# A change to a kernel

A Trainium2 kernel in raw Bass. Each change is traced through the code before it is run; then its result is given, and at the end why.

## The inputs

From the reference program:

~~~python
D_MODEL = 1024
BATCH = 1
SEQ = 256
DEPTH = 2
HEAD_DIM = 64
HEADS_PER_GROUP = 8
DILATION_GROUPS = ((128, 1), (512, 4), (2048, 16))
N_GROUPS = len(DILATION_GROUPS)
N_ATTN_HEADS = N_GROUPS * HEADS_PER_GROUP
QKV_WIDTH = N_ATTN_HEADS * HEAD_DIM
ATTN_OUT = HEADS_PER_GROUP * HEAD_DIM
CONV_WIDTH = D_MODEL
CONV_K = 3
D_FF = ((8 * D_MODEL // 3) + 127) // 128 * 128
IN_WIDTH = 3 * QKV_WIDTH + 3 * CONV_WIDTH + 2 * D_MODEL
NUM_BUCKETS = 32
MAX_DISTANCE = 2048
BLOCK = 128
N_SUB = 3
EPS = 1e-6
NEG_INF = -1e30
MLSTM_INNER = 2 * D_MODEL
MLSTM_HEADS = 4
MLSTM_HEAD_DIM = MLSTM_INNER // MLSTM_HEADS
MLSTM_CONV = 4
QKV_BLOCK = 4
MLSTM_CHUNK = 128
S5_GROUP = 16
S5_GROUPS = D_MODEL // S5_GROUP
S5_STATE = 64
S5_CHUNK = 128
DT_MIN = 0.001
DT_MAX = 0.1
D_FF_2 = 2816
N_EXPERTS = 8
TOP_K = 2
N_EVEN = (DEPTH + 1) // 2
N_ODD = DEPTH // 2
DEEPNORM_ALPHA = (2 * DEPTH) ** 0.25
DEEPNORM_BETA = (8 * DEPTH) ** -0.25
LN_EPS = 1e-5
_drawn_inputs = setup_inputs
def setup_inputs(seed=0):
    out = dict(first_inputs(seed))
    for name, value in second_inputs(seed + 1).items():
        if name != "x":
            out[name + "_2"] = value
    return out
def setup_inputs(seed=0):
    import zlib
    import numpy as np
    out = dict(_drawn_inputs(seed))
    spreads = {}
    factors = {'ada_b_2': 3.736,
     'ln_mix_g_2': 3.49,
     'ln_mix_b_2': 3.45,
     'ln_ffn_g_2': 3.708,
     'ln_ffn_b_2': 3.578,
     'mlstm_conv_b_2': 8.0,
     'mlstm_norm_w_2': 8.0,
     'mlstm_skip_2': 8.0,
     's5_lambda_re_2': 64.0,
     's5_lambda_im_2': 64.0,
     's5_b_re_2': 64.0,
     's5_b_im_2': 62.944,
     's5_c_re_2': 41.848,
     's5_c_im_2': 59.536,
     's5_log_dt_2': 60.096,
     's5_b_glu_2': 8.0}
    for name, (base, spread) in spreads.items():
        noise = np.random.default_rng([zlib.crc32(name.encode()), seed]).standard_normal(out[name].shape)
        drawn = base * np.exp(spread * noise) if base else spread * noise
        out[name] = __import__('jax').numpy.asarray(drawn.astype(out[name].dtype))
    for name, factor in factors.items():
        out[name] = (out[name] * factor).astype(out[name].dtype)
    return out
~~~

## The kernel

This version passes the check below. Parts that the changes do not touch are left out, as marked.

~~~python
from contextlib import ExitStack
import numpy as np
import concourse.bass as bass
from concourse import mybir
F32 = mybir.dt.float32
U32 = mybir.dt.uint32
I32 = mybir.dt.int32
ALU = mybir.AluOpType
ACT = mybir.ActivationFunctionType
AX = mybir.AxisListType.X
P = 128
D = 1024
S = 256
DEPTH = 2
DT = D // P
# ... lines 16 to 23 left out
QT = NG * HG * HD // P
VW = NG * HG * HD
MT = 16
# ... lines 27 to 44 left out
SLOTS = 3
# ... lines 46 to 49 left out
class Linear:
    def __init__(self, chunks, groups, width, source, adas=0, **also):
        self.chunks, self.groups, self.width, self.source = chunks, groups, width, source
        self.adas, self.also = adas, also
        self.full, self.free = [0] * LIN, [0] * LIN
        self.at = []
        for j in range(chunks):
            row = []
            for m in range(groups):
                b = (j * groups + m) % LIN
                row.append((b, self.full[b], self.free[b]))
                self.free[b] += 1
                if m < groups - 1:
                    self.full[b] += 1
            self.at.append(row)
            if j == SLOTS - 1:
                self.per_full, self.per_free = list(self.full), list(self.free)
        self.order = [(kind, n) for n in range(max(chunks, adas))
                      for kind, many in (("ada", adas), ("main", chunks)) if n < many]
        both = bool(chunks and adas)
        self.rounds = (min(chunks, adas) if both else max(chunks, adas)) // SLOTS
        self.step = 2 if both else 1
    def counts(self):
        c = {"chunk": self.chunks + self.adas, "of " + self.source: self.chunks, **self.also}
        for b in range(LIN):
            c[f"full{b}"] = self.full[b]
            c[f"free{b}"] = self.free[b]
        if self.adas:
            c["of ada"] = self.adas
        return c
class Rounds:
    def __init__(self, rounds, chunks, depth, source):
# ... lines 82 to 84 left out
        self.at, n = [], 0
        for groups in chunks:
# ... lines 87 to 94 left out
            self.at.append(row)
# ... lines 96 to 102 left out
class Sides:
    def __init__(self, edges, source):
        self.source, self.edges, self.parts = source, edges, len(edges) - 1
    def counts(self):
        return {"chunk": 2 * self.parts, "of " + self.source: 2, **{f"free{b}": 1 for b in range(LIN)}}
# ... lines 108 to 120 left out
def stages():
    up = lambda src, adas=0: Linear(11, 4, 32 * P, src, adas)
    down = lambda src: Linear(4, 2, 44 * P, src)
    norm = with_(uses(b5=1), squares=DT, most_squares=1, root=1, scaled=DT, h=DT)
    ln = with_(uses(b5=1, b6=1), mean=DT, squares=DT, root=1, h=DT)
    ln_after = with_(ln, most_x=1)
    ln_along = with_(ln, x_summed=DT)
    logits = with_(uses(b4=4, b5=4), maxima=1, probs=HG, bias_in=16)
    mix = uses(b4=4, b5=4, b6=1, b7=1)
# ... lines 130 to 136 stand in the diff
        "norm1": norm,
        "qk": Linear(6, 4, 32 * P, "w_qk", 6), "v": Linear(3, 4, 32 * P, "w_v"),
# ... lines 139 to 156 stand in the diff
        "gates": with_(uses(b4=1, b5=1), gate_logs=1, rows=1),
        "rows_t": with_(uses(b4=1, b5=1, b6=1), floor=1, decays=1),
        "scores": uses(b0=1, b1=1, b2=1, b3=1),
        "numer": with_(uses(b0=2, b1=2, b2=2, b3=2, b7=1), mvar=1, mroot=1, hn=1),
        "h_t": with_(uses(b0=2, b1=2, b2=2, b3=2), mh=1),
        "m_out": Linear(4, 2, 32 * P, "m_out"), "ln0": ln_after,
        "up3": up("up_3", 12), "down3": down("down_3"),
        "s5_b": {"s5_dt": 1, "s5_turns": 1, "s5_trig": 1, "s5_lags": 1, "s5_consts": 1, "s5_tables": 1, "s5_waves": 1},
# ... lines 165 to 168 left out
        "glu": Linear(4, 4, 32 * P, "glu"), "ln2": ln_along,
        "router": with_(uses(b4=2, b5=1), top=1, ratio=1, gate=1, picked=1),
# ... lines 171 to 179 left out
class Plan:
    def __init__(self):
        self.stage, self.base, self.period = {}, {}, {}
        total = {}
        for part, times in stages():
            start, run = dict(total), dict(total)
            for name, what in part.items():
                self.stage[name] = what
                self.base[name] = dict(run)
                for k, n in (what.counts() if not isinstance(what, dict) else what).items():
# ... lines 190 to 197 left out
class Place:
    def __init__(self, plan, name, rep=0):
        self.name, self.what, self.rep = name, plan.stage[name], rep
        self.base, self.period = plan.base[name], plan.period[name]
    def of(self, signal, k=0, i=0, per=0):
        n = self.base.get(signal, 0) + k
        for reg, step in ((self.rep, self.period.get(signal, 0)), (i, per)):
            if isinstance(reg, int):
# ... lines 206 to 209 left out
    def slot(self, pos, i=0, step=1):
        n = self.base.get("chunk", 0) + pos
        use = n // SLOTS
        for reg, per in ((self.rep, self.period["chunk"] // SLOTS), (i, step)):
            if isinstance(reg, int):
                use = use + reg * per
            elif per:
                use = reg * per + use
        return n % SLOTS, use
def walk(p, loop, main=None, ada=None):
    lin, do = p.what, {"main": main, "ada": ada}
    first = SLOTS * lin.step * lin.rounds
    if lin.rounds > 1:
        for i in loop(lin.rounds):
            for pos, (kind, n) in enumerate(lin.order[:SLOTS * lin.step]):
                if do[kind]:
                    do[kind](n, i, p.slot(pos, i, lin.step))
    else:
        first = 0
    for pos, (kind, n) in enumerate(lin.order):
        if pos >= first and do[kind]:
            do[kind](n, 0, p.slot(pos))
def loop_on(eng):
    def loop(times):
        with eng.Fori(0, times) as i:
            yield i
    return loop
def at(i, step, k):
    return i * step + k if not isinstance(i, int) else i * step + k
class Steps:
# ... lines 240 to 242 left out
    def one(self):
        self.n += 1
        return 1
    def count(self, but=0):
        n = self.n - but
        for reg, step in self.rounds:
            n = reg * step + n
        return n
    def loop(self, name, times):
        with self.eng.Fori(0, times) as i:
            start = self.n
            self.rounds.append((i, self.periods.get(name, 1)))
            yield i
            self.rounds.pop()
            self.periods[name] = self.n - start
        self.n = start + self.periods[name] * times
def vector_columns():
    cols, n = {}, 0
    for name, k in (("ada_b", DEPTH * 9 * DT), ("ada_b_2", DEPTH * 6 * DT),
# ... lines 262 to 268 left out
        cols[name] = n
        n += k
    return cols, n
VEC, VECS = vector_columns()
def build(nc, dram, out, periods):
    plan = Plan()
    with ExitStack() as ctx:
        sb = lambda name, shape, dt=F32: ctx.enter_context(nc.sbuf_tensor(name, shape, dt))
# ... lines 277 to 284 left out
        vec = sb("vec", [P, VECS])
        ident = sb("ident", [P, P])
        ones = sb("ones", [P, P])
        cond = sb("cond", [P, D])
        lvec = sb("lvec", [P, 6 * DT])
        mod = sb("mod", [P, 6 * DT])
        mod_next = sb("mod_next", [P, 6 * DT])
        ada_acc = sb("ada_acc", [P, 6 * DT])
        mod1 = sb("mod1", [P, 6 * DT])
        gain = sb("gain", [P, DT])
# ... lines 295 to 304 left out
        count = sb("count", [1, NE], I32)
# ... lines 306 to 309 left out
        vcol = lambda name, k=0, n=1: vec[:, VEC[name] + k:VEC[name] + k + n]
        mid, act2 = tiles(0, FT), tiles(FT, 2)
        qk = tiles(0, 2 * QT)
# ... lines 313 to 322 left out
        xm, zs, xc = tiles(0, MT), tiles(16, MT), tiles(32, MT)
# ... lines 324 to 382 left out
        dve_done = sem("dve_done")
        pool_done = sem("pool_done")
        block = ctx.enter_context(nc.Block())
        def place(name, rep=0):
            return Place(plan, name, rep)
# ... lines 388 to 391 left out
        def last_ada(p):
            return p.slot(p.what.order.index(("ada", p.what.adas - 1)))
        def group_end(p, j, m, i, where):
            if m == p.what.groups - 1:
                return chunk_done[where[0]], where[1] + 2
            b, k, _ = p.what.at[j][m]
            return bank_full[b], products(p, b, k, i, 0 if isinstance(i, int) else p.what.per_full[b])
        def round_end(p, c, m, i, after=0):
            n, b, k, _ = p.what.at[c][m]
            if m == len(p.what.at[c]) - 1:
                slot, use = p.slot(c, i)
                return chunk_done[slot], use + after + 2
            return bank_full[b], products(p, b, k + after * p.what.per_full[b], i, p.what.per_full[b])
# ... lines 405 to 408 left out
        def _(sp):
            for dst, src in ((x_tok, dram["x"]), (ident[:, :], dram["ident"]), (vec[:, :], dram["vec"]),
# ... lines 411 to 415 left out
            def stream(p):
                def load(source, width):
                    def chunk(n, i, where):
                        slot, use = where
                        src = dram[source][p.of("of " + source, n, i, SLOTS)]
                        sp.wait_ge(chunk_done[slot], use + 1)
                        sp.dma_start(ring[:, slot, 0:width], src).then_inc(chunk_in[slot], 16)
                    return chunk
                walk(p, loop_on(sp), load(p.what.source, p.what.width), load("ada", 32 * P))
            def stream_rounds(p):
                lin = p.what
                with sp.Fori(0, lin.rounds) as i:
                    src = dram[lin.source][p.of("of " + lin.source, 0, i, 1)]
                    for c, (lo, hi) in enumerate(zip(lin.edges, lin.edges[1:])):
                        slot, use = p.slot(c, i)
                        sp.wait_ge(chunk_done[slot], use + 1)
                        sp.dma_start(ring[:, slot, 0:hi - lo], src[:, lo:hi]).then_inc(chunk_in[slot], 16)
            def stream_sides(p):
                down = p.what
                for side in range(2):
                    src = dram[down.source][p.of("of " + down.source, side)]
                    for part, (lo, hi) in enumerate(zip(down.edges, down.edges[1:])):
                        slot, use = p.slot(side * down.parts + part)
                        sp.wait_ge(chunk_done[slot], use + 1)
                        sp.dma_start(ring[:, slot, 0:(hi - lo) * 512], src[:, lo * 512:hi * 512]).then_inc(chunk_in[slot], 16)
            for part, times in stages():
                names = [n for n in part if not isinstance(plan.stage[n], (dict, Made))]
# ... lines 443 to 460 left out
        def _(pe):
            loop = loop_on(pe)
            def chunk_landed(where):
                slot, use = where
                pe.wait_ge(chunk_in[slot], use * 16 + 16)
                return slot
            def close(ins, p, j, m, slot):
                b = p.what.at[j][m][0]
                if m == p.what.groups - 1:
# ... lines 470 to 472 left out
            def linear(p, moving, ready=None, after=None, reads_k=None):
                lin = p.what
                depth = lin.width // P // lin.groups
                def chunk(j, i, where):
                    slot = chunk_landed(where)
                    for m in range(lin.groups):
                        b, _, k_free = lin.at[j][m]
                        pe.wait_ge(bank_free[b], reads(p, b, k_free, i, 0 if isinstance(i, int) else lin.per_free[b]))
# ... lines 481 to 491 left out
                walk(p, loop, chunk)
            def norm(p):
# ... lines 494 to 498 left out
            def mean(p):
                pe.wait_ge(bank_free[5], reads(p, 5))
                if "most_x" in p.what:
# ... lines 502 to 522 left out
            def ffn(up, down, ready=None, after=None):
                linear(up, lambda k, n: h[:, k, :], ready)
                for b in range(LIN):
                    pe.wait_ge(bank_free[b], reads(down, b))
                linear(down, lambda k, n: mid[:, k, :], after=after)
            def v_product(p):
                for j in range(3):
                    slot = chunk_landed(p.slot(j))
                    for m in range(4):
                        b, _, k_free = p.what.at[j][m]
# ... lines 533 to 539 left out
            def logits(p, g):
                for n in range(HG):
                    b, off, f = 4 + n % 2, HD * (n % 2), g * HG // 2 + n // 2
                    q, k = qk[off:off + HD, f, :], qk[off:off + HD, QT + f, :]
# ... lines 544 to 599 left out
            with pe.Fori(0, DEPTH) as l:
                on = lambda name: place(name, l)
                norm(on("norm0"))
                ffn(on("up0"), on("down0"), on("norm0"))
                norm(on("norm1"))
                linear(on("qk"), lambda k, n: h[:, k, :], on("norm1"))
# ... lines 606 to 610 left out
                linear(on("cb"), lambda k, n: h[:, k, :])
                linear(on("gate_a"), lambda k, n: h[:, k, :])
# ... lines 613 to 622 left out
                linear(on("wo"), lambda k, n: merged[:, k, :])
                norm(on("norm2"))
                ffn(on("up2"), on("down2"), on("norm2"))
            norm(place("final_norm"))
            linear(place("xm"), lambda k, n: h[:, k, :], place("mod3"))
# ... lines 628 to 631 left out
            linear(place("vT"), lambda k, n: xm[:, n, :])
# ... lines 633 to 636 left out
            for t in range(TT):
                for b in range(LIN):
                    m = t * LIN + b
                    pe.wait_ge(bank_free[b], reads(p, b, t))
                    for n in range(4):
                        f = 4 * b + n
                        mm = pe.matmul(bank(b)[:, n * P:(n + 1) * P], xm[:, f, t * P:(t + 1) * P],
# ... lines 644 to 688 left out
            parts = lambda t: ((0, 0),) if t == 0 else ((P, 0), (S, 1))
            pe.wait_ge(bank_free[7], reads(p, 7))
            for n in range(MH):
                for t in range(TT):
                    for q, (c, s_t) in enumerate(parts(t)):
                        mm = pe.matmul(psum[:, 7 * 512 + t * MH + n:7 * 512 + t * MH + n + 1],
                                       score[:, n, c:c + P], ones[:, 0:1], start=(q == 0),
                                       stop=(q == len(parts(t)) - 1))
            mm.then_inc(signal["full7"], 1)
            for n in range(MH):
                for t in range(TT):
                    b, u = (2 * n + t) % LIN, (2 * n + t) // LIN
                    pe.wait_ge(bank_free[b], reads(p, b, u))
                    for q, (c, s_t) in enumerate(parts(t)):
                        mm = pe.matmul(bank(b), score[:, n, c:c + P], mv[:, s_t, n * 512:(n + 1) * 512],
                                       start=(q == 0), stop=(q == len(parts(t)) - 1))
# ... lines 705 to 717 left out
            linear(place("m_out"), lambda k, n: mh[:, k, :])
# ... lines 719 to 733 left out
            def kernels_out():
                p = place("s5_k")
                pe.wait_ge(signal["s5_lags"], place("s5_b").of("s5_lags", 1))
                for b in (4, 7):
# ... lines 738 to 748 left out
                    first = 4 if b == 7 else 0
                    pe.matmul(bank(b).rearrange("p (f c) -> p f c", f=4)[:, :, 0:32], ident[:, :],
                              skip[:, first:first + 4, :], start=False, stop=True).then_inc(bank_full[b], 1)
            ffn(place("up3"), place("down3"), place("ln0"), {2: kernels_out})
# ... lines 753 to 757 left out
            def states_in(q):
                b = 2 * (q % 2)
                pos = q // 2
                slot, use = place("s5_v").slot(1 + pos)
# ... lines 762 to 776 left out
            def lags_out():
                slot, use = place("s5_v").slot(0)
# ... lines 779 to 828 left out
            pe.wait_ge(signal["gate"], p.of("gate", 1))
# ... lines 830 to 843 left out
            def up_rounds(p, gp, width):
                lin = p.what
                columns = ((0, P // 2), (P // 2, P)) if width <= NARROW else ((0, P),)
                with pe.Fori(0, lin.rounds) as i:
                    for c, members in enumerate(lin.at):
                        slot = chunk_landed(p.slot(c, i))
                        for m, (n, b, _, k_free) in enumerate(members):
                            pe.wait_ge(bank_free[b], reads(p, b, k_free, i, lin.per_free[b]))
                            for k in range(lin.depth):
                                if c == 0 and m == 0:
                                    fb, use = gathered(k)
                                    pe.wait_ge(bank_free[fb], reads(gp, fb, use) + 1)
# ... lines 856 to 863 left out
            def expert(e, width):
# ... lines 865 to 875 left out
                for f in range(DT):
                    b, use = gathered(f)
                    pe.wait_ge(bank_free[b], reads(p, b, use))
# ... lines 879 to 884 left out
                down = p.what
                late = plan.stage["upE"].at[-1][-3:]
# ... lines 887 to 889 left out
                for side in range(2):
                    for part, (first, last) in enumerate(zip(down.edges, down.edges[1:])):
                        slot = chunk_landed(p.slot(side * down.parts + part))
                        if side == 0 and part == down.parts - 1:
                            for _, b, _, _ in late:
                                pe.wait_ge(bank_free[b], reads(p, b))
                        for n in reversed(range(lists)):
                            for k in range(first, last):
                                mm = pe.matmul(bank(2 * side + n)[0:slots(n), :],
                                               mid[:, k, n * P:n * P + slots(n)],
                                               ring[:, slot, (k - first) * 512:(k - first + 1) * 512],
# ... lines 901 to 915 left out
            with pe.Fori(0, NE) as e:
                many = pe.value_load(count[0:1, bass.ds(e, 1)], min_val=0, max_val=S)
# ... lines 918 to 933 left out
        def _(act):
            steps = Steps(act, periods["act"])
            def evacuate(p, mine, do):
                lin = p.what
                def chunk(j, i, where):
                    for m in mine:
                        b, _, k = lin.at[j][m]
                        act.wait_ge(*group_end(p, j, m, i, where))
                        do(j, m, i, half(b)).then_inc(bank_free[b], 1)
                walk(p, loop_on(act), chunk)
            def gated(p, func, buf, bias_col=None):
                lin = p.what
                def chunk(j, i, where):
                    for m in (0, 2):
                        b, _, k = lin.at[j][m]
                        act.wait_ge(*group_end(p, j, m, i, where))
                        act.wait_ge(bank_free[b + 1], reads(p, b + 1, k, i, 0 if isinstance(i, int) else lin.per_free[b]))
                        act.activation(buf[:, m // 2, :], half(b), func).then_inc(bank_free[b], 1)
                walk(p, loop_on(act), chunk)
# ... lines 953 to 955 left out
            def norm(p):
# ... lines 957 to 962 left out
                for k in range(DT):
                    act.wait_ge(signal["scaled"], p.of("scaled", k + 1))
                    act.activation(h[:, k, :], h[:, k, :], ACT.Identity, bias=mod[:, k:k + 1]).then_inc(signal["h"], 1)
# ... lines 966 to 990 left out
            act.wait_ge(signal["cond_in"], place("ada0").of("cond_in", 0))
            act.activation(cond[:, :], cond[:, :], ACT.Silu).then_inc(signal["cond_set"], 1)
            for b in range(LIN):
                act.wait_ge(bank_free[b], reads(place("norm0", 0), b))
            for l in steps.loop("layer", DEPTH):
                on = lambda name: place(name, l)
                norm(on("norm0"))
                gated(on("up0"), ACT.Silu, act2)
                norm(on("norm1"))
                evacuate(on("qk"), (0, 2), lambda j, m, i, ps:
                         act.activation(qk[:, at(i, 12, 4 * j + m), :], ps, ACT.Copy))
# ... lines 1002 to 1007 left out
                evacuate(on("gate_a"), range(4), lambda j, m, i, ps:
# ... lines 1009 to 1022 left out
                norm(on("norm2"))
                gated(on("up2"), ACT.Silu, act2)
            norm(place("final_norm"))
            evacuate(place("xm"), (0, 2), lambda j, m, i, ps:
                     act.activation(xm[:, at(i, 12, 4 * j + m), :], ps, ACT.Copy))
            evacuate(place("z"), range(4), lambda j, m, i, ps:
                     act.activation(zs[:, at(i, 12, 4 * j + m), :], ps, ACT.Silu))
            p = place("mconv")
            for f in range(MT):
                act.wait_ge(signal["conv"], p.of("conv", f + 1))
                e = act.activation(xc[:, f, :], xc[:, f, :], ACT.Silu, bias=vcol("mlstm_conv_b_2", f))
# ... lines 1034 to 1059 left out
            gated(place("up3"), ACT.Silu, act2)
# ... lines 1061 to 1063 left out
            act.activation(dt, vcol("s5_log_dt_2", 0, ST), ACT.Exp).then_inc(signal["s5_dt"], 1)
# ... lines 1065 to 1068 left out
            def kernels_in():
                p, kp = place("s5_v"), place("s5_k")
                slot, use = p.slot(0)
                act.wait_ge(chunk_done[slot], use + 1)
# ... lines 1073 to 1076 left out
                for b in (4, 7):
                    act.wait_ge(bank_full[b], products(kp, b))
                    first = 16 if b == 7 else 0
                    for j in range(SB):
                        for q in range(4):
                            e = act.activation(lags[32 * j:32 * j + 32, first + q:first + 16:4, 32 * j:P],
# ... lines 1083 to 1097 left out
            def inputs_in(g):
                p, b = place("s5_v"), 2 * (g % 2)
                slot, use = p.slot(1 + g // 4)
                if g % 4 == 0:
                    act.wait_ge(chunk_done[slot], use + 1)
# ... lines 1103 to 1133 left out
            for j in range(4):
                for m in (0, 2):
                    b, _, k = p.what.at[j][m]
# ... lines 1137 to 1139 left out
                    act.activation(val2[:, m // 2, :], half(b + 1), ACT.Sigmoid,
                                   bias=vcol("s5_b_glu_2", DT + f)).then_inc(bank_free[b + 1], 1)
# ... lines 1142 to 1149 left out
            for e in steps.loop("expert", NE):
# ... lines 1151 to 1156 left out
                lin = p.what
                with act.Fori(0, lin.rounds // 2) as i:
                    for c, members in enumerate(lin.at):
                        for m, (n, b, _, k) in enumerate(members):
                            act.wait_ge(*round_end(p, c, m, i))
                            act.activation(mid[:, at(i, lin.groups, n), :], half(b), ACT.Silu).then_inc(bank_free[b], 1)
                p = place("downE", e)
                for side in range(2):
                    slot, use = p.slot((side + 1) * p.what.parts - 1)
                    act.wait_ge(chunk_done[slot], use + 2)
# ... lines 1167 to 1175 left out
        def _(dve):
            steps = Steps(dve, periods["dve"])
            def loop(p):
                return lambda times: steps.loop(f"{p.name} chunks", times)
            def ada_sums(p):
                def chunk(n, i, where):
                    slot, use = where
                    dve.wait_ge(chunk_in[slot], use * 16 + 16)
                    for m in range(4):
                        c = 4 * n + m
                        col = ada_acc[:, c:c + 1] if isinstance(i, int) else ada_acc[:, bass.ds(i * 12 + c, 1)]
                        w = ring[:, slot, m * D:(m + 1) * D]
                        e = dve.scalar_tensor_tensor(w, w, 1.0, cond[:, :], ALU.mult, ALU.mult, accum_out=col)
                        if m < 3:
# ... lines 1190 to 1201 stand in the diff
                def chunk(j, i, where):
                    for m in mine:
                        dve.wait_ge(*group_end(p, j, m, i, where))
                        do(j, m, i, half(lin.at[j][m][0])).then_inc(bank_free[lin.at[j][m][0]], 1)
                walk(p, loop(p), chunk, sums)
            def gated(p, buf, dst, sums=None):
                lin = p.what
                def chunk(j, i, where):
                    for m in (1, 3):
                        b, _, k = lin.at[j][m]
                        dve.wait_ge(*group_end(p, j, m, i, where))
                        dve.wait_ge(bank_free[b - 1], reads(p, b - 1, lin.at[j][m - 1][2], i, 0 if isinstance(i, int) else lin.per_free[b - 1]) + 1)
                        o = dst[:, at(i, 6, 2 * j + m // 2), :]
                        dve.tensor_tensor(o, buf[:, m // 2, :], half(b), ALU.mult).then_inc(bank_free[b], 1)
                walk(p, loop(p), chunk, sums)
# ... lines 1217 to 1231 left out
            def add_to_x(p, scale, after):
                lin = p.what
                for j in range(lin.chunks):
                    for m in range(lin.groups):
                        f, b = j * lin.groups + m, lin.at[j][m][0]
                        if f > 1 and "most_squares" in after.what:
                            squares_so_far(after, f - 1)
                        elif f > 1:
                            for k in range(LIN):
                                dve.wait_ge(bank_free[k], reads(after, k) - 2 + (k < f) + (k + 4 < f))
                            x_so_far(after, f - 1)
                        dve.wait_ge(*group_end(p, j, m, 0, p.slot(j)))
                        dve.scalar_tensor_tensor(x[:, f, :], half(b), scale[:, f:f + 1], x[:, f, :],
                                                 ALU.mult, ALU.add).then_inc(bank_free[b], 1)
# ... lines 1246 to 1254 left out
            def norm(p, dst, gains):
# ... lines 1256 to 1258 left out
                                             ALU.mult, ALU.mult).then_inc(dve_done, steps.one())
                dve.wait_ge(dve_done, steps.count())
            def norm_mod(p):
                mean_square(p, 5, EPS)
                for k in range(DT):
                    dve.scalar_tensor_tensor(h[:, k, :], x[:, k, :], gain[:, k:k + 1], rms[:, :],
                                             ALU.mult, ALU.mult).then_inc(signal["scaled"], 1)
            def modulate(shift, scale):
# ... lines 1267 to 1281 stand in the diff
                    dve.wait_ge(bank_free[b], reads(p, b))
# ... lines 1283 to 1291 stand in the diff
                dve.wait_ge(bank_full[5], products(p, 5))
                dve.tensor_scalar(rms[:, :], half(5), 1.0 / D, None, ALU.mult).then_inc(bank_free[5], 1)
                dve.wait_ge(bank_free[5], reads(p, 5, 0) + 1)
                for k in range(DT):
                    dve.tensor_tensor(x[:, k, :], x[:, k, :], rms[:, :], ALU.subtract).then_inc(signal["mean"], 1)
                if meanwhile[1]:
                    meanwhile[1]()
                mean_square(p, 6, LN_EPS)
# ... lines 1300 to 1380 left out
            for b in range(LIN):
                dve.wait_ge(bank_full[b], products(p, b))
                dve.tensor_copy(x[:, 2 * b:2 * b + 2, :], bank(b)).then_inc(bank_free[b], 1)
            p = place("bias_rows")
            dve.wait_ge(bank_full[4], products(p, 4))
            dve.tensor_tensor(bias_row[:, 0:383], psum[0:NG * HG, 4 * 512:4 * 512 + 383], off_mask,
                              ALU.add).then_inc(bank_free[4], 1)
            dve.wait_ge(rows_out, 16)
# ... lines 1389 to 1395 stand in the diff
                on = lambda name: place(name, l)
                for b in range(LIN):
                    dve.wait_ge(bank_free[b], reads(on("norm0"), b))
                dve.tensor_copy(lvec[:, 0:3 * DT], vec[:, bass.ds(l * (3 * DT) + VEC["norm_g"], 3 * DT)]).then_inc(dve_done, steps.one())
# ... lines 1400 to 1416 stand in the diff
                gated(on("ccch"), cc2, u_t)
                mix(on("mix0"), 0)
                logits(on("logits1"), 1)
# ... lines 1420 to 1425 stand in the diff
                         dve.tensor_tensor(merged[:, 4 * j + m, :], sig_c[:, 4 * j + m, :], ps, ALU.mult))
                mix(on("mix2"), 2)
                combine(on("combine"), on("mix2"))
                p = on("attn_out")
                for m in range(DT):
                    b = p.what.at[0][m][0]
                    dve.wait_ge(*group_end(p, 0, m, 0, p.slot(0)))
                    dve.tensor_tensor(sig_a[:, m, :], sig_a[:, m, :], half(b), ALU.mult).then_inc(bank_free[b], 1)
# ... lines 1434 to 1459 stand in the diff
                                  None, ALU.mult).then_inc(dve_done, steps.one())
            dve.wait_ge(dve_done, steps.count())
            for lag in range(1, MC):
                for f in range(MT):
                    e = dve.scalar_tensor_tensor(xc[:, f, lag:S], xm[:, f, 0:S - lag],
                                                 vcol("mlstm_conv_w_2", (MC - 1 - lag) * MT + f),
                                                 xc[:, f, lag:S], ALU.mult, ALU.add)
                    if lag == MC - 1:
# ... lines 1468 to 1526 left out
            for f in range(MT):
                dve.tensor_scalar(xc[:, f, :], xc[:, f, :], vcol("mlstm_skip_2", f), None, ALU.mult).then_inc(dve_done, steps.one())
# ... lines 1529 to 1569 left out
            for f in range(MT):
                b, u = (f // 2) % LIN, f // 8
                if f % 2 == 0:
                    dve.wait_ge(bank_full[b], products(p, b, u))
                e = dve.scalar_tensor_tensor(mh[:, f, :], half(b, f % 2), vcol("mlstm_norm_w_2", f),
                                             xc[:, f, :], ALU.mult, ALU.add)
                if f % 2:
                    e.then_inc(bank_free[b], 1)
                else:
                    e.then_inc(dve_done, steps.one())
# ... lines 1580 to 1592 stand in the diff
            lr, li = vcol("s5_lambda_re_2", 0, ST), vcol("s5_lambda_im_2", 0, ST)
            def tt(o, a, b, op):
                dve.tensor_tensor(o, a, b, op).then_inc(dve_done, steps.one())
            def settled():
                dve.wait_ge(dve_done, steps.count())
            def times(out_r, out_i, a_r, a_i, k_r, k_i, first, second):
                kr, ki = (s(k).unsqueeze(2).to_broadcast([P, ST, 32]) for k in (k_r, k_i))
                tt(tmp_a, a_i, ki, ALU.mult)
# ... lines 1601 to 1604 left out
                tt(out_r, out_r, tmp_a, first)
# ... lines 1606 to 1678 left out
            down = place("down3")
            for f in range(DT):
                j, m = f // 2, f % 2
                b = down.what.at[j][m][0]
# ... lines 1683 to 1686 left out
                dve.wait_ge(*group_end(down, j, m, 0, down.slot(j)))
# ... lines 1688 to 1697 left out
            take_second(place("ln1"), 0, 6 * DT)
# ... lines 1699 to 1709 left out
            layer_norm(place("ln1"), vcol("ln_ffn_g_2", 0, DT), vcol("ln_ffn_b_2", 0, DT), (turns_first, turns_second))
            sp5 = place("s5")
            for half_of in range(2):
                for k in range(4 * half_of, 4 * half_of + 4):
                    dve.tensor_scalar(h[:, k, :], x[:, k, :], mod1[:, DT + k:DT + k + 1], mod[:, k:k + 1],
# ... lines 1715 to 1724 left out
            for q in range(4):
# ... lines 1726 to 1729 left out
                if q % 2:
                    slot, use = place("s5_v").slot(1 + q // 2)
                    dve.wait_ge(chunk_done[slot], use + 2)
# ... lines 1733 to 1761 left out
            for j in range(4):
                for m in (0, 2):
                    b, _, k = p.what.at[j][m]
                    f = 2 * j + m // 2
                    dve.wait_ge(*group_end(p, j, m, 0, p.slot(j)))
                    dve.wait_ge(bank_free[b + 1], reads(p, b + 1, p.what.at[j][m + 1][2]) + 1)
                    dve.scalar_tensor_tensor(y_t[:, f, :], half(b), vcol("s5_b_glu_2", f),
# ... lines 1769 to 1774 left out
            layer_norm(place("ln2"), vcol("ln_mix_g_2", DT, DT), vcol("ln_mix_b_2", DT, DT))
# ... lines 1776 to 1780 left out
            gate = small[:, 64:80].rearrange("p (t n) -> p t n", t=TT)
# ... lines 1782 to 1800 left out
            for t in range(TT):
                dve.tensor_scalar(gate[:, t, :], iota8[:, :], idx[:, t, 0:1], small[:, 132 + t:133 + t],
# ... lines 1803 to 1806 left out
            dve.tensor_tensor(gate, gate, gate2, ALU.add).then_inc(dve_done, steps.one())
# ... lines 1808 to 1811 left out
            for t in range(TT):
                e = dve.scalar_tensor_tensor(chosen[:, t * NE:(t + 1) * NE], iota8[:, :], idx[:, t, 0:1], gate2[:, t, :],
                                             ALU.is_equal, ALU.add)
                if t == TT - 1:
                    e.then_inc(signal["gate"], 1)
# ... lines 1817 to 1832 left out
            dve.tensor_copy(listed[:, 0:NE, TT:2 * TT], gate.rearrange("p t e -> p e t")).then_inc(dve_done, steps.one())
# ... lines 1834 to 1851 left out
            for e in steps.loop("expert", NE):
# ... lines 1853 to 1855 left out
                for f in range(1, DT, 2):
                    b, use = gathered(f)
                    dve.wait_ge(bank_full[b], products(p, b, use))
                    dve.tensor_copy(h[:, f, :], half(b)).then_inc(bank_free[b], 1)
                p = place("upE", e)
                lin = p.what
                for i in steps.loop("upE rounds", lin.rounds // 2):
                    for c, members in enumerate(lin.at):
                        for m, (n, b, _, k) in enumerate(members):
                            dve.wait_ge(*round_end(p, c, m, i, lin.rounds // 2))
                            o = mid[:, at(i, lin.groups, n), :]
                            dve.tensor_tensor(o, o, half(b), ALU.mult).then_inc(bank_free[b], 1)
                pick(at(e, 1, 1))
                p = place("downE", e)
                for side in range(2):
                    slot, use = p.slot((side + 1) * p.what.parts - 1)
                    dve.wait_ge(chunk_done[slot], use + 2)
# ... lines 1873 to 1883 left out
            layer_norm(place("ln3"), vcol("ln_ffn_g_2", DT, DT), vcol("ln_ffn_b_2", DT, DT))
# ... lines 1885 to 1890 left out
        def _(pool):
# ... lines 1892 to 1896 left out
            def load_cond(row):
                src = bass.AP(dram["cond"].tensor, row * D, [[0, P], [1, D]])
# ... lines 1899 to 1904 left out
            src = bass.AP(dram["bias_rows"].tensor, P - 1, [[383, NG * HG], [-1, P], [1, S]])
            pool.dma_start(dram["bias_table"], src).then_inc(table_out, 16)
            pool.wait_ge(table_out, 16)
            for l in range(DEPTH):
                for g in range(NG):
                    p = place(f"logits{g}", l)
                    if g:
                        before = place(f"logits{g - 1}", l)
                        pool.wait_ge(bank_free[4], reads(before, 4, 3) + 1)
                        pool.wait_ge(bank_free[5], reads(before, 5, 3) + 1)
                    else:
                        for b in range(LIN):
                            pool.wait_ge(bank_free[b], reads(place("norm1", l), b))
                    src = dram["bias_table"][g * HG:(g + 1) * HG].rearrange("h i j -> i h j")
                    pool.dma_start(bias[:, :, :], src).then_inc(signal["bias_in"], 16)
                slot, use = last_ada(place("qk", l))
                pool.wait_ge(chunk_done[slot], use + 2)
                load_cond(l)
            for b in range(LIN):
                pool.wait_ge(bank_free[b], reads(place("gates"), b))
            pool.dma_start(w_gate_m, dram["m_gates"]).then_inc(mgate_in, 16)
            pool.dma_start(tri, dram["tri"]).then_inc(mgate_in, 16)
            for b in range(LIN):
                pool.wait_ge(bank_free[b], reads(place("ln0"), b))
            for dst, name in ((b_re, "s5_b_re"), (b_im, "s5_b_im"), (c_re, "s5_c_re"), (c_im, "s5_c_im"),
                              (skip[:, :, :], "s5_skip"), (steps_s5[:, :], "steps")):
                pool.dma_start(dst, dram[name]).then_inc(s5_in, 16)
# ... lines 1932 to 1985 left out
        "steps": np.tile(np.arange(1, NB + 1, dtype=np.float32), (P, 1)),
    }
def layout(a):
    qkv = 3 * VW
    cat = lambda parts: np.concatenate(parts, axis=0)
# ... lines 1991 to 1993 left out
    arrays = {
        "x": a["x"].reshape(TT, P, D).transpose(1, 0, 2),
        "vec": np.concatenate([columns(s5_states(name, a[name])) for name in VEC], axis=1),
# ... lines 1997 to 2000 left out
        "up": cat([paired(a["ffn_w_gate"][l, n], a["ffn_w_up"][l, n]) for l in two for n in range(2)]),
        "down": cat([by_tile(a["ffn_w_down"][l, n], 2) for l in two for n in range(2)]),
# ... lines 2003 to 2005 left out
        "w_cb": cat([by_tile(part(l, 0), 4) for l in two]),
        "w_gates": cat([by_tile(part(l, n), 4) for l in two for n in (3, 4)]),
# ... lines 2008 to 2010 left out
        "m_xm": by_tile(a["mlstm_w_in_2"][0][:, 0:MT * P], 4),
        "m_z": by_tile(a["mlstm_w_in_2"][0][:, MT * P:], 4),
# ... lines 2013 to 2016 left out
        "m_out": by_tile(a["mlstm_w_out_2"][0], 2),
# ... lines 2018 to 2052 left out
~~~

## The check

Each version is built for the chip and then run in the instruction-level simulator with its race detector on. The run must end, and the outputs must be finite and agree with the reference within bounds. A version can fail by a data race, a semaphore race, a deadlock, NaN or inf, wrong values, a read of memory that it has not written, or a refusal by the build. The simulator fills memory that was never written with NaN and refuses most reads of bytes that still belong to an earlier tile.

## Change 1, to the kernel above

~~~diff
--- before.py
+++ after.py
@@ -130,7 +130,7 @@
     prologue = {
         "load_x": with_(uses(b0=1, b1=1, b2=1, b3=1), cond_in=16, cond_set=1),
         "bias_rows": uses(b4=1),
-        "ada0": Linear(0, 4, 32 * P, "none", adas=6),
+        "ada0": Linear(0, 4, 32 * P, "none", adas=4),
     }
     layer = {
         "norm0": norm, "up0": up("up", 6), "down0": down("down"),
@@ -139,18 +139,18 @@
         "logits0": logits,
         "ccch": Linear(4, 4, 32 * P, "w_ccch"),
         "mix0": mix, "logits1": logits,
-        "cb": Linear(2, 4, 32 * P, "w_cb"), "gate_a": Linear(2, 4, 32 * P, "w_gates"),
+        "cb": Linear(2, 4, 32 * P, "w_cb"), "gate_a": Linear(2, 4, 32 * P, "w_gates", 2),
         "mix1": mix, "logits2": logits,
         "gate_b": Linear(2, 4, 32 * P, "w_gates"), "conv_out": Linear(2, 4, 32 * P, "w_conv_out"),
         "mix2": mix, "combine": with_(uses(b6=1, b7=1), shift=1, weights=1, mixed=1),
         "attn_out": Linear(1, 8, 32 * P, "w_attn_out", merged=1),
         "wo": Linear(2, 4, 32 * P, "w_o"), "cond": {"cond_in": 16, "cond_set": 1},
-        "norm2": norm, "up2": up("up", 6), "down2": down("down"),
+        "norm2": norm, "up2": up("up", 4), "down2": down("down"),
     }
     second = {
         "final_norm": with_(norm, scaled=0, h=0),
         "mod3": {"h": DT},
-        "xm": Linear(4, 4, 32 * P, "m_xm", 3), "z": Linear(4, 4, 32 * P, "m_z", 3),
+        "xm": Linear(4, 4, 32 * P, "m_xm", 4), "z": Linear(4, 4, 32 * P, "m_z", 4),
         "mconv": {"conv": MT, "xc": 1},
         "q": Linear(1, 16, 16 * P, "m_q"), "k": Linear(1, 16, 16 * P, "m_k"),
         "vT": Linear(1, 16, 16 * P, "m_v"), "vtok": Linear(1, 8, 16 * P, "m_v_again"),
@@ -1190,12 +1190,13 @@
                             e.then_inc(dve_done, steps.one())
                     e.then_inc(chunk_done[slot], 1)
                 return chunk
-            def ada_next(p, col, bias_cols):
-                n = 4 * p.what.adas
+            def ada_next(p, *parts):
                 slot, use = last_ada(p)
                 dve.wait_ge(chunk_done[slot], use + 2)
-                dve.tensor_tensor(mod_next[:, col:col + n], ada_acc[:, 0:n], bias_cols,
-                                  ALU.add).then_inc(dve_done, steps.one())
+                first = 0
+                for to, bias_cols, n in parts:
+                    dve.tensor_tensor(to, ada_acc[:, first:first + n], bias_cols, ALU.add).then_inc(dve_done, steps.one())
+                    first += n
                 dve.wait_ge(dve_done, steps.count())
             def evacuate(p, mine, do, sums=None):
                 lin = p.what
@@ -1267,15 +1268,12 @@
                 for k in range(DT):
                     dve.tensor_scalar(h[:, k, :], x[:, k, :], mod1[:, scale + k:scale + k + 1],
                                       mod[:, shift + k:shift + k + 1], ALU.mult, ALU.add).then_inc(signal["h"], 1)
-            def take_first(p, sub, half_gate):
+            def take_first(p, sub):
                 for b in range(LIN):
                     dve.wait_ge(bank_free[b], reads(p, b))
-                dve.tensor_copy(mod[:, 0:3 * DT], mod_next[:, 0:3 * DT]).then_inc(dve_done, steps.one())
-                dve.wait_ge(dve_done, steps.count())
-                dve.scalar_tensor_tensor(gain[:, :], mod[:, DT:2 * DT], 1.0,
+                dve.tensor_copy(mod[:, 0:2 * DT], mod_next[:, 0:2 * DT]).then_inc(dve_done, steps.one())
+                dve.scalar_tensor_tensor(gain[:, :], mod_next[:, DT:2 * DT], 1.0,
                                          lvec[:, sub * DT:(sub + 1) * DT], ALU.add, ALU.mult).then_inc(dve_done, steps.one())
-                if half_gate:
-                    dve.tensor_scalar(mod[:, 2 * DT:3 * DT], mod[:, 2 * DT:3 * DT], 0.5, None, ALU.mult).then_inc(dve_done, steps.one())
                 dve.wait_ge(dve_done, steps.count())
             def take_second(p, a, z):
                 for b in range(LIN):
@@ -1283,9 +1281,14 @@
                 dve.tensor_copy(mod[:, a:z], mod_next[:, a:z]).then_inc(dve_done, steps.one())
                 dve.tensor_scalar(mod1[:, a:z], mod_next[:, a:z], 1.0, None, ALU.add).then_inc(dve_done, steps.one())
                 dve.wait_ge(dve_done, steps.count())
-            def ada_b(n, l=0):
-                c = VEC["ada_b"] + n * 3 * DT
-                return vec[:, c:c + 3 * DT] if isinstance(l, int) else vec[:, bass.ds(l * (9 * DT) + c, 3 * DT)]
+            def ada_b(n, a, z, l=0):
+                c = VEC["ada_b"] + n * 3 * DT + a * DT
+                cols = vec[:, c:c + (z - a) * DT] if isinstance(l, int) else vec[:, bass.ds(l * (9 * DT) + c, (z - a) * DT)]
+                return cols, (z - a) * DT
+            new_shift_scale, gate_cols = mod_next[:, 0:2 * DT], mod[:, 2 * DT:3 * DT]
+            def halve_gate():
+                dve.tensor_scalar(gate_cols, gate_cols, 0.5, None, ALU.mult).then_inc(dve_done, steps.one())
+                dve.wait_ge(dve_done, steps.count())
             def layer_norm(p, g, b, meanwhile=(None, None)):
                 if meanwhile[0]:
                     meanwhile[0]()
@@ -1389,7 +1392,7 @@
             p = place("ada0")
             dve.wait_ge(signal["cond_set"], p.of("cond_set", 0))
             walk(p, loop(p), None, ada_sums(p))
-            ada_next(p, 0, ada_b(0))
+            ada_next(p, (new_shift_scale, *ada_b(0, 0, 2)))
             for f in range(1, DT - 1):
                 squares_so_far(place("norm0", 0), f)
             for l in steps.loop("layer", DEPTH):
@@ -1400,17 +1403,17 @@
                 dve.tensor_copy(lvec[:, 3 * DT:6 * DT],
                                 vec[:, bass.ds(l * (3 * DT) + VEC["conv_w"], 3 * DT)]).then_inc(dve_done, steps.one())
                 dve.wait_ge(dve_done, steps.count())
-                gate = mod[:, 2 * DT:3 * DT]
-                take_first(on("norm0"), 0, True)
+                take_first(on("norm0"), 0)
                 norm_mod(on("norm0"))
                 gated(on("up0"), act2, mid, ada_sums(on("up0")))
-                ada_next(on("up0"), 0, ada_b(1, l))
-                add_to_x(on("down0"), gate, on("norm1"))
-                take_first(on("norm1"), 1, False)
+                ada_next(on("up0"), (gate_cols, *ada_b(0, 2, 3, l)), (new_shift_scale, *ada_b(1, 0, 2, l)))
+                halve_gate()
+                add_to_x(on("down0"), gate_cols, on("norm1"))
+                take_first(on("norm1"), 1)
                 norm_mod(on("norm1"))
                 evacuate(on("qk"), (1, 3), lambda j, m, i, ps:
                          dve.tensor_copy(qk[:, at(i, 12, 4 * j + m), :], ps), ada_sums(on("qk")))
-                ada_next(on("qk"), 0, ada_b(2, l))
+                ada_next(on("qk"), (gate_cols, *ada_b(1, 2, 3, l)), (new_shift_scale, *ada_b(2, 0, 2, l)))
                 evacuate(on("v"), (1, 3), lambda j, m, i, ps:
                          dve.tensor_copy(vtok[:, m // 2, j * 512 + S:(j + 1) * 512], ps))
                 logits(on("logits0"), 0)
@@ -1420,6 +1423,8 @@
                 conv(on("cb"))
                 evacuate(on("cb"), range(4), lambda j, m, i, ps:
                          dve.tensor_tensor(conv_t[:, 4 * j + m, :], conv_t[:, 4 * j + m, :], ps, ALU.mult))
+                walk(on("gate_a"), loop(on("gate_a")), None, ada_sums(on("gate_a")))
+                ada_next(on("gate_a"), (mod_next[:, 2 * DT:3 * DT], *ada_b(2, 2, 3, l)))
                 mix(on("mix1"), 1)
                 logits(on("logits2"), 2)
                 evacuate(on("conv_out"), range(4), lambda j, m, i, ps:
@@ -1434,26 +1439,28 @@
                 for b in range(LIN):
                     dve.wait_ge(bank_free[b], reads(on("wo"), b))
                 dve.tensor_tensor(merged[:, :, :], merged[:, :, :], sig_a[:, :, :], ALU.add).then_inc(signal["merged"], 1)
-                add_to_x(on("wo"), gate, on("norm2"))
+                add_to_x(on("wo"), gate_cols, on("norm2"))
                 dve.wait_ge(signal["cond_set"], on("cond").of("cond_set", 1))
-                take_first(on("norm2"), 2, True)
+                take_first(on("norm2"), 2)
+                dve.tensor_scalar(gate_cols, mod_next[:, 2 * DT:3 * DT], 0.5, None, ALU.mult).then_inc(dve_done, steps.one())
+                dve.wait_ge(dve_done, steps.count())
                 norm_mod(on("norm2"))
                 gated(on("up2"), act2, mid, ada_sums(on("up2")))
-                ada_next(on("up2"), 0, ada_b(3, l))
-                add_to_x(on("down2"), gate, place("norm0", at(l, 1, 1)))
+                ada_next(on("up2"), (new_shift_scale, *ada_b(3, 0, 2, l)))
+                add_to_x(on("down2"), gate_cols, place("norm0", at(l, 1, 1)))
             p = place("final_norm")
             norm(p, x, vcol("final_g", 0, DT))
-            take_second(place("mod3"), 0, 3 * DT)
+            take_second(place("mod3"), 0, 2 * DT)
             modulate(0, DT)
-            rest = VEC["ada_b_2"] + 3 * DT
+            rest = VEC["ada_b_2"] + 2 * DT
             evacuate(place("xm"), (1, 3), lambda j, m, i, ps:
                      dve.tensor_copy(xm[:, at(i, 12, 4 * j + m), :], ps), ada_sums(place("xm")))
-            ada_next(place("xm"), 3 * DT, vec[:, rest:rest + 12])
+            ada_next(place("xm"), (mod_next[:, 2 * DT:4 * DT], vec[:, rest:rest + 2 * DT], 2 * DT))
             for b in range(LIN):
                 dve.wait_ge(bank_free[b], reads(place("z"), b))
             p = place("z")
             walk(p, loop(p), None, ada_sums(p))
-            ada_next(p, 3 * DT + 12, vec[:, rest + 12:rest + 24])
+            ada_next(p, (mod_next[:, 4 * DT:6 * DT], vec[:, rest + 2 * DT:rest + 4 * DT], 2 * DT))
             p = place("mconv")
             for f in range(MT):
                 dve.tensor_scalar(xc[:, f, :], xm[:, f, :], vcol("mlstm_conv_w_2", (MC - 1) * MT + f),
@@ -1580,13 +1587,13 @@
             for b in range(LIN):
                 dve.wait_ge(bank_free[b], reads(place("m_out"), b))
             dve.tensor_tensor(mh[:, :, :], mh[:, :, :], zs[:, :, :], ALU.mult).then_inc(signal["mh"], 1)
-            take_second(place("m_out"), 3 * DT, 6 * DT)
+            take_second(place("m_out"), 2 * DT, 6 * DT)
             scale_x()
             add_to_x(place("m_out"), mod1[:, 2 * DT:3 * DT], place("ln0"))
             layer_norm(place("ln0"), vcol("ln_mix_g_2", 0, DT), vcol("ln_mix_b_2", 0, DT))
             modulate(3 * DT, 4 * DT)
             gated(place("up3"), act2, mid, ada_sums(place("up3")))
-            ada_next(place("up3"), 0, vcol("ada_b_2", 6 * DT, 6 * DT))
+            ada_next(place("up3"), (mod_next[:, :], vcol("ada_b_2", 6 * DT, 6 * DT), 6 * DT))
             scale_x()
             p = place("s5_b")
             s = lambda k: s5s[:, k, :]
~~~

### Trace

1. The hunks in order.
- `ada0` has 4 ada chunks instead of 6 (`ring` slots, `chunk_in`, `chunk_done`, `ada_acc`).
- `gate_a` gains 2 ada chunks, `up2` goes from 6 to 4, and `xm` and `z` go from 3 to 4 each.
- `ada_next` takes parts (target, bias columns, count).
- `take_first` copies only 2*DT columns and no longer halves the gate.
- `ada_b` takes a column range. `gate_cols` is `mod[:, 16:24]`, and `halve_gate` is new.
- The call after `ada0` writes `mod_next[:, 0:16]`.
- The calls after `up0` and `qk` write `gate_cols` and `mod_next[:, 0:16]`.
- After `cb`, DVE walks the ada chunks of `gate_a`, reading `cond`, and writes `mod_next[:, 16:24]`.
- `norm2` sets its gate from `mod_next`. `up2`, `mod3`, `xm`, `z` and `m_out` get new column ranges, and `up3` uses the new signature.

2. Ada stream total. Before: 6 + 2*(6+6+6) + 3 + 3 + 12 = 60. After: 4 + 2*(6+6+2+4) + 4 + 4 + 12 = 60. The tables need 2*72 + 96 = 240 columns at 4 per chunk, which is 60 chunks. The source index stays in bounds.

3. Slots. One layer has up0 17, down0 4, qk 12, v 3, ccch 4, cb 2, gate_a 4, gate_b 2, conv_out 2, attn_out 1, wo 2, up2 15 and down2 4, which sum to 72. That is 24 uses of each of the three slots, so `self.period["chunk"] // SLOTS` is exact. The prologue is 2 chunks shorter and xm plus z are 2 longer, so positions after `z` are the old ones. Between them `n % SLOTS` moves for some of the stages, and SP, PE and DVE all compute it through `p.slot`.

4. Does a shorter ada list break a walk? `ada0`: rounds = 4//3 = 1, so `lin.rounds > 1` is false and all four chunks run unrolled, with `c = 4 * n + m` from 0 to 15. `up2`: rounds = 4//3 = 1, so 15 positions run unrolled with i = 0, and `dst[:, at(i, 6, 2 * j + m // 2), :]` ends at 21, inside 22 tiles. `gate_a`: rounds = 2//3 = 0, unrolled, with columns 0 to 7. Its missing `per_full` is used only when i is a register. `up0` and `qk` keep two rounds of six. These close.

5. Modulation columns. `ada0` fills sub 0 shift and scale (16 columns). `up0` gives 24: gate 0 (8), then shift and scale of sub 1 (16). `qk` gives gate 1 and shift/scale 2. `gate_a` gives gate 2 (8). `up2` gives `ada_b(3, 0, 2, l)`, the next layer's shift and scale. At l = 1 that offset is 72 + 72 = 144 past `VEC["ada_b"]`, the start of `ada_b_2`. `xm` then adds columns 16:32 and `z` 32:48. `take_second(place("mod3"), 0, 2 * DT)` and the later `2 * DT, 6 * DT` cover all six blocks. Each value has its writer before its reader.

6. Is the gate changed under a reader? `ada_next(on("up0"), (gate_cols, ...` precedes `add_to_x(on("down0"), gate_cols, ...)` on DVE, and `halve_gate` follows the `dve_done` wait. The `qk` call replaces the gate only after `add_to_x` of down0, and its value serves `wo`. ACT's printed read is `bias=mod[:, k:k + 1]`, columns 0 to 7, disjoint from 16:24. `gate_a` writes only `mod_next[:, 16:24]`, leaving shift/scale 2 in 0:16. In `take_first`, the copy and the gain operation both read the settled `mod_next` and write different tiles, so dropping the wait between them is sound.

7. Can the new `gate_a` walk block the ring? The order is ada0, main0, ada1, main1. DVE evacuates `cb`, then consumes both ada chunks. PE's printed order is `cb`, `gate_a`, and ACT evacuates all four `gate_a` groups. SP waits `chunk_done[slot] >= use + 1`. DVE first needs the `cb` products, and their chunks are loaded ahead of `gate_a`. No cycle appears.

8. Who writes `cond` around the new reader? Every ada sum runs `dve.scalar_tensor_tensor(w, w, 1.0, cond[:, :], ALU.mult, ALU.mult, accum_out=col)`. Pool reloads `cond` each layer:
`slot, use = last_ada(place("qk", l))`, `pool.wait_ge(chunk_done[slot], use + 2)`, `load_cond(l)`.
The guard names the last ada chunk of `qk`. That was the last reader of the old vector while only `up0` and `qk` carried ada work before the reload. Now `gate_a` reads `cond` too, and the guard is unchanged.

9. Could Pool's earlier waits delay the load past `gate_a`? Before the load, Pool runs g = 0, 1, 2. For g = 2 it waits `reads(before, 4, 3) + 1` and `reads(before, 5, 3) + 1` with `before` = `logits1`. The `qk` chunk count was met long before. So the load may issue once `logits1` has been read out of banks 4 and 5. On DVE the sequence is `logits(on("logits1"), 1)`, `conv(on("cb"))`, evacuation of `cb`, then the `gate_a` sums. No printed Pool wait reaches `gate_a`'s chunks or anything after `logits1`.

10. Could DVE be held until the load ends? The walk waits only `chunk_in[slot], use * 16 + 16` for the ring. DVE's wait on the reload is `dve.wait_ge(signal["cond_set"], on("cond").of("cond_set", 1))`, standing after `wo`. Neither direction is ordered: the DMA write into all of `cond` and eight DVE reads per layer (2 chunks times 4) are concurrent. The body of `load_cond` is partly left out, but it receives only a row; the printed caller's guard ends at `qk`. The Trainium skill's DMA page gives the completion semaphore as the ordering that is available, and its overview says that unsynchronised concurrent access to the same memory is a hazard. Nothing here supplies that wait.

11. Value consequence. The reload brings a vector before its SiLU, which ACT applies later; ACT's in-loop lines are left out. At l = 1 it brings row 1. If the write lands before or between the `gate_a` sums, gate 2 is computed from the wrong vector. At l = 0 the same unordered pair already exists, so the detector meets it in the first layer, before any output is compared.

12. Weighing. The stream total, slot period, columns and gate lifetime close. The `cond` overwrite against the `gate_a` sums is open on every schedule, because no wait relates the two; wrong gate values are only a possible later result. The forecast is a data race on `cond` between Pool's DMA and DVE in layer 0. The remaining doubt is the hidden part of `load_cond`.

Verdict before the run: it fails with a data race (chance of passing: 5 in 100).

### Result

The version failed with a data race.

~~~text
RaceCondition: Single-core race (core 0)
READ(cond) without proper synchronization with prior op WRITE(cond) that updates cond_in to 32, but this READ only waited on cond_in >= 16. The prior op is SDMA packets on SWDGE queue 0 (qPoolDynamic) engines 0,1,2,3,4,5,6,7,8,9,10,11,12,13,14,15 (#6 on engine 0).
Prior Instruction I-10924 :  PL DMACopy wait:S[chunk_done2]>=13 out=[dt.float32@cond_set:[[1024, 128], [1, 1024]]] in=[dt.float32@in_cond_dram_set:[[0, 128], [1, 1024]]] queue=qPoolDynamic mode=Copy oob_is_err=True cce_op=AluOpType.bypass single_packet=False ant_dge_precooked=False  update:S[cond_in]+=16
Current Instruction I-8848 : DVE TensorScalarPtr wait:S[chunk_in1]>=R[DVE_tmp_8845] out=[dt.float32@ring_set+5632:[[16896, 128], [1, 1024]], dt.float32@ada_acc_set:[[48, 128], [1, 1]]] in=[dt.float32@ring_set+5632:[[16896, 128], [1, 1024]], 1, dt.float32@cond_set:[[1024, 128], [1, 1024]]] op0=AluOpType.mult reverse0=False op1=AluOpType.mult reverse1=False apply_transpose=False is_tensor_scalar_addr=False is_scalar_tensor_tensor=True is_tensor_tensor_scan=False negate_second_output=False  update:S[dve_done]++1
~~~

## Trying a fix

Step 8 found it: Pool's `chunk_done2>=13` is the last `qk` ada chunk, while DVE's `chunk_in1` read of `cond` is `gate_a`'s first, having waited only `cond_in >= 16` against a write reaching 32. The guard must name `gate_a`'s last ada chunk.

~~~diff
--- before.py
+++ after.py
@@ -1925,5 +1925,5 @@
                     src = dram["bias_table"][g * HG:(g + 1) * HG].rearrange("h i j -> i h j")
                     pool.dma_start(bias[:, :, :], src).then_inc(signal["bias_in"], 16)
-                slot, use = last_ada(place("qk", l))
+                slot, use = last_ada(place("gate_a", l))
                 pool.wait_ge(chunk_done[slot], use + 2)
                 load_cond(l)
~~~

In layer 0 the guard becomes `chunk_done[0] >= 18`, reached only after DVE's last `gate_a` sum, so every read of the old `cond` precedes the reload. Pool has issued all three bias loads by then, so the wait should close no cycle. The doubt is in left-out ACT lines: a `cond_in` wait before work that `gate_a` needs would deadlock, but the `cond` stage stands after `wo`. A hidden second fault is the smaller risk. Chance of passing: 88 in 100.

The patched version passed the check.

The run confirms that the moved guard satisfies the check and that the feared ACT deadlock, a guess at left-out lines, does not occur; no chip run of the patched version is shown. The try's "must name" is too strict: another wait would also do if it puts the reload after the last `gate_a` sum and closes no cycle. The patch cures the fault and keeps all of change 1. It gives up only the overlap of the reload with the work up to the last `gate_a` sum, which the correct order excludes. No printed line shows another reload to mend.

## Why change 1 failed

The rule comes from the code and the message: the DMA that overwrites `cond` must wait for its last reader of the old vector. In the kernel before the change that reader was the last ada sum of `qk`, so `last_ada(place("qk", l))` protected the reload.

A chip is exposed too: the skill's overview calls unsynchronised access to the same memory a hazard, and no wait in the failing version holds the DMA back until the `gate_a` sums have read `cond`. No chip run is shown, so wrong gate values there are only possible.

The trace in hindsight. The forecast was right. Steps 8 to 10 decided it, and they hold. Recounted: 60 ada chunks before and after, 72 chunks per layer, 15 positions for `up2`, eight reads per layer, offset 144 in `ada_b`. Step 11's placing of the first clash in layer 0 agrees with the count that the message gives for `cond_in`. Steps 10 and 11 left open the hidden part of `load_cond` and ACT's in-loop lines; the message settles the first, since the printed DMA itself carries the guard's wait on `chunk_done2` and no other. The patched version passed, which supports steps 2 to 7 within the simulator.

To carry over. When a change gives a later stage a read of a buffer that another engine's DMA reloads, recompute which reader is last and check that the reload's waits, directly or through other waits, put it after that one.
